# A change to a kernel

A Trainium2 kernel in Tile. Each change is traced through the code before it is run; then its result is given, and at the end why.

## The inputs

From the reference program:

~~~python
D_MODEL = 1024
BATCH = 1
SEQ = 512
DEPTH = 2
DEC_BATCH = 8
DEC_SEQ = 8
PAST_LEN = 4096
PAGE_SIZE = 128
N_META = 16
N_MIXERS = 2
N_LAYERS_A = (DEPTH + 1) // 2
N_LAYERS_B = DEPTH // 2
S5_WIDTH = D_MODEL
S5_GROUP = 16
S5_GROUPS = S5_WIDTH // S5_GROUP
S5_STATE = 64
RG_WIDTH = D_MODEL
RG_BLOCKS = 4
RG_BLOCK = RG_WIDTH // RG_BLOCKS
RG_CONV = 4
RG_C = 8.0
FF_WIDTH = 2816
FF_CONV = 3
DN_ALPHA = (2 * DEPTH) ** 0.25
DN_BETA = (8 * DEPTH) ** -0.25
LN_EPS = 1e-5
kernel_name = "s5_rglru_convffn_deepnorm_meta_step"
~~~

The reference program's inputs, by name, type and shape:

~~~text
x_prompt: float32 [1, 512, 1024]
x_sample: float32 [8, 8, 1024]
state_s5_re: float32 [1, 8, 64, 64]
state_s5_im: float32 [1, 8, 64, 64]
state_rg_h: float32 [1, 8, 1024]
state_rg_conv: float32 [1, 8, 3, 1024]
state_ffn_conv: float32 [2, 8, 2, 5632]
meta_tokens: float32 [16, 1024]
s5_w_in: float32 [1, 1024, 1024]
s5_lam_re: float32 [1, 64, 64]
s5_lam_im: float32 [1, 64, 64]
s5_log_step: float32 [1, 64]
s5_b_re: float32 [1, 64, 64, 16]
s5_b_im: float32 [1, 64, 64, 16]
s5_c_re: float32 [1, 64, 16, 64]
s5_c_im: float32 [1, 64, 16, 64]
s5_d: float32 [1, 1024]
s5_w_out: float32 [1, 1024, 2048]
rg_w_in: float32 [1, 1024, 2048]
rg_conv_w: float32 [1, 4, 1024]
rg_conv_b: float32 [1, 1024]
rg_w_gates: float32 [1, 4, 256, 512]
rg_b_gates: float32 [1, 2048]
rg_lam: float32 [1, 1024]
rg_w_out: float32 [1, 1024, 1024]
ffn_w_up: float32 [2, 1024, 5632]
ffn_conv_w: float32 [2, 3, 5632]
ffn_conv_b: float32 [2, 5632]
ffn_w_down: float32 [2, 2816, 1024]
ln_g: float32 [2, 2, 1024]
ln_b: float32 [2, 2, 1024]
~~~

## The kernel

This version passes the check below. Parts that the changes do not touch are left out, as marked.

~~~python
import math
from contextlib import ExitStack
import concourse.bass as bass
import concourse.tile as tile
from concourse import mybir
from concourse.masks import make_identity
F32 = mybir.dt.float32
F32R = mybir.dt.float32r
I32 = mybir.dt.int32
AF = mybir.ActivationFunctionType
ALU = mybir.AluOpType
P = 128
NT = 592
TP = 528
HALF = 296
C0 = 216
DM = 8
FT = 22
NP = 32
CH = 8
NK = 74
KP = 66
ALPHA = 4.0 ** 0.25
EPS = 1e-5
MAGIC = 1.5 * 2.0 ** 23
GROUPS = ((0, 8), (8, 15), (15, 22))
AHEAD = (8, 15)
NQ = 4
NG = 2 * NQ
SHARED = (2, 5, 7)
CENTER = 4
PJ0 = 5
S5_COLS = dict(lre=(0, 32), lim=(32, 64), ls=(64, 96), dsk=(96, 104), sre=(104, 360), sim=(360, 616),
               sst=(616, 1128))
S5_N0, S5_N = 104, 1128
SM_COLS = dict(fcw=(0, 264), fcb=(264, 352), rcw=(352, 384), rcb=(384, 392), bg=(392, 408), lam=(408, 416),
               lng=(416, 448), lnb=(448, 480), h0=(480, 544), rhist=(544, 736))
SM_N = 736
def ffn_keys(l):
    keys = []
    up = lambda q: [("up", l, q), ("up", l, q + FT)]
    done = 0
    for g, (k0, k1) in enumerate(GROUPS):
        while done < min(k1 + 1, FT):
            keys += up(done)
            done += 1
        keys += [("down", l, g, m) for m in range(DM)]
    return keys
def rg_keys():
    x = lambda n: [("rgin", DM + 2 * n), ("rgin", DM + 2 * n + 1)] if n < 4 else []
    gate = lambda n: [("rgin", 2 * n), ("rgin", 2 * n + 1)] if n < 4 else []
    keys = x(0) + x(1) + gate(0) + [("rgg", 0)]
    for n in range(1, 4):
        keys += x(n + 1) + [("rgg", n)] + gate(n)
    return keys + [("rgout", m) for m in range(DM)]
def trunk(tc, x, xn, s5p, s5bc, smp, fhist, w5i, w5o, wri, wrg, wro, wup, wdn, o_y, o_s5, o_rgh, o_rgc, o_ffc):
    nc = tc.nc
    V, G, A, T = nc.vector, nc.gpsimd, nc.scalar, nc.tensor
    with ExitStack() as ctx:
        cst = ctx.enter_context(tc.tile_pool(name="cst", bufs=1))
        wp = ctx.enter_context(tc.tile_pool(name="wp", bufs=1))
        hlp = ctx.enter_context(tc.tile_pool(name="hlp", bufs=1))
        rp = ctx.enter_context(tc.tile_pool(name="rp", bufs=1))
        RES = [rp.tile([P, NT], F32, name=f"res{m}") for m in range(DM)]
        pp = ctx.enter_context(tc.tile_pool(name="pp", bufs=1, space=bass.MemoryType.PSUM))
        order = [0, 1, 2, 3]
        def psum(i=None):
            i = order[0] if i is None else i
            order.remove(i)
            order.append(i)
            return pp.tile([P, 1024], F32, tag=f"mm{i}", name="mm")
# ... lines 72 to 92 left out
        at = {"load": 0, "hi": 0, "conv": 0, "get": 0}
        def load(to):
            while at["load"] < min(to, len(keys)):
                src, kk = source(keys[at["load"]])
                t = wp.tile([P, 8, P], F32, tag="wraw", name="wraw", bufs=3)
                nc.sync.dma_start(t[:, 0:kk, :], src)
                raw[at["load"]] = (t, kk)
                at["load"] += 1
        def convert_hi(to):
            while at["hi"] < min(to, len(keys)):
                t, kk = raw[at["hi"]]
                hi = wp.tile([P, 8, P], F32R, tag="whi", name="whi", bufs=4)
                A.activation(hi[:, 0:kk, :], t[:, 0:kk, :], AF.Copy)
                ready[at["hi"]] = [hi, None]
                at["hi"] += 1
        def convert_lo(to, eng=V):
            while at["conv"] < min(to, len(keys)):
                t, kk = raw.pop(at["conv"])
                hi = ready[at["conv"]][0]
                lo = wp.tile([P, 8, P], F32R, tag="wlo", name="wlo", bufs=4)
                eng.tensor_tensor(lo[:, 0:kk, :], t[:, 0:kk, :], hi[:, 0:kk, :].bitcast(F32), op=ALU.subtract)
                ready[at["conv"]][1] = lo
                at["conv"] += 1
        def pump(load_to, conv_to, eng=V):
            load(load_to)
            while at["conv"] < min(conv_to, len(keys)):
                convert_hi(at["conv"] + 1)
                convert_lo(at["conv"] + 1, eng)
        def weights(key, ahead=True, eng=V):
            i = at["get"]
            assert keys[i] == key, (keys[i], key)
            at["get"] += 1
            if ahead:
                pump(i + 5, i + 3, eng)
            return ready.pop(i)
        def mm3(out, w, k, xh, xl, start, stop):
            hi, lo = w
            T.matmul(out, hi[:, k, :], xh, start=start, stop=False)
            T.matmul(out, hi[:, k, :], xl, start=False, stop=False)
            T.matmul(out, lo[:, k, :], xh, start=False, stop=stop)
        def part(ps, w, srcs, cols, k0=0, k1=None, first=True, last=True, wk=0):
            k1 = len(srcs) if k1 is None else k1
            into(ps[:, C0 + cols[0]:C0 + cols[1]], w, srcs, cols, k0, k1, first, last, wk)
        def into(out, w, srcs, cols, k0, k1, first, last, wk=0):
            c0, c1 = cols
            for k in range(k0, k1):
                xh, xl = srcs[k]
                mm3(out, w, wk + k, xh[:, c0:c1], xl[:, c0:c1], first and k == k0, last and k == k1 - 1)
        def split(src, hi, lo, scols=slice(0, NT)):
            A.activation(hi[:, scols], src[:, scols], AF.Copy)
            V.tensor_tensor(lo[:, scols], src[:, scols], hi[:, scols].bitcast(F32), op=ALU.subtract)
        ident = cst.tile([P, P], F32, name="ident")
        make_identity(nc, ident)
        ones = cst.tile([P, P], F32, name="ones")
        V.memset(ones, 1.0 / 1024.0)
        sm = cst.tile([P, SM_N], F32, name="sm")
# ... lines 149 to 156 left out
        def hlpair():
            return (hlp.tile([P, NT], F32R, tag="hl", name="hi", bufs=16),
                    hlp.tile([P, NT], F32R, tag="hl", name="lo", bufs=16))
        def expm1_steps(pool, src, shape, name, both=True):
            def t(tag, dt=F32):
                return pool.tile(shape, dt, tag=f"ex_{tag}_{shape[1]}", name=f"{name}_{tag}")
# ... lines 163 to 181 left out
            ex = pool.tile(shape, F32, name=f"{name}_ex")
# ... lines 183 to 190 left out
            res = pool.tile(shape, F32, name=f"{name}_em1")
# ... lines 192 to 194 left out
        def expm1(*args):
            g = expm1_steps(*args)
            while True:
                try:
                    next(g)
                except StopIteration as end:
                    return end.value
        FULL = ((0, HALF), (HALF, NT))
        HX = [hlpair() for _ in range(DM)]
        GY, GL, GW = [None] * DM, {}, {}
        def glu_part(m, h, k1, ahead=True):
            if m not in GW:
                GW[m] = (weights(("s5out", m), ahead), weights(("s5out", m + DM), ahead))
            ps, k0 = GL.pop((m, h), None) or (psum(), 0)
            c0, c1 = FULL[h]
            for i, w in enumerate(GW[m]):
                for k in range(k0, k1):
                    mm3(ps[:, 512 * i:512 * i + HALF], w, k, GY[k][0][:, c0:c1], GY[k][1][:, c0:c1], k == 0, k == DM - 1)
            GL[m, h] = ps, k1
        with ExitStack() as c5:
            dp = c5.enter_context(tc.tile_pool(name="dp", bufs=1, space=bass.MemoryType.DRAM))
            s5 = c5.enter_context(tc.tile_pool(name="s5", bufs=1))
            sp0 = s5.tile([P, S5_N0], F32, name="sp0")
            nc.sync.dma_start(sp0, s5p[:, 0:S5_N0])
            sp1 = s5.tile([P, 2, NP, 8], F32, name="sp1")
            bB = s5.tile([P, DM, 2, NQ * 16], F32, name="bB")
            col = lambda n: sp0[:, S5_COLS[n][0]:S5_COLS[n][1]]
            lre, lim, ls, dsk = col("lre"), col("lim"), col("ls"), col("dsk")
            sb = s5.tile([P, 2 * CH - 1, 16], F32, name="lagsb")
            G.memset(sb[:, 0:CH - 1, :], 0.0)
            diag = s5.tile([P, 16], F32, name="diag")
# ... lines 226 to 228 left out
            bsts = [s5.tile([P, 2, NQ, 32], F32, name=f"bst{b}") for b in range(2)]
            for t in bsts:
                G.memset(t, 0.0)
            sel_a, sel_b = (s5.tile([P, NQ, 16, CH], F32, name=f"sel{n}") for n in range(2))
# ... lines 233 to 240 left out
            apr, api, nai = (s5.tile([P, NP, CH + 1], F32, name=f"ap{n}") for n in range(3))
            G.memset(apr[:, :, 0:1], 1.0)
            G.memset(api[:, :, 0:1], 0.0)
            def wide():
                return s5.tile([P, 2, HALF], F32, tag="t", name="t", bufs=4)
            stage = [RES[k] if k < 4 else wide().rearrange("p a t -> p (a t)") for k in range(DM)]
            def split_x(k, h):
                c = slice(HALF * h, HALF * h + HALF)
                nc.sync.dma_start(stage[k][:, c], x[k, :, c])
                A.activation(HX[k][0][:, c], stage[k][:, c], AF.Copy)
                V.tensor_tensor(HX[k][1][:, c], stage[k][:, c], HX[k][0][:, c].bitcast(F32), op=ALU.subtract)
            S = [P, NP]
            cnt = [0]
            def small(shape=None, dt=F32):
                cnt[0] += 1
                if shape is not None:
                    return s5.tile(shape, dt, name=f"pv{cnt[0]}")
                n, slots = cnt[0], NT // NP
                v = RES[DM - 1 - n // slots][:, NP * (n % slots):NP * (n % slots) + NP]
                return v if dt == F32 else v.bitcast(dt)
# ... lines 261 to 264 left out
            def tt(a, b, op, out):
                V.tensor_tensor(out, a, b, op=op)
            def parameters():
# ... lines 268 to 305 left out
                def cmul(a, n, o0):
                    shape = [P, NP, n]
                    ar, ai = (v[:, :, a:a + 1].to_broadcast(shape) for v in (apr, api))
                    xr, xi = (v[:, :, 1:1 + n] for v in (apr, api))
                    outr, outi = (v[:, :, o0:o0 + n] for v in (apr, api))
                    t = tc_[:, :, 0:n]
                    yield tt(ai, xi, ALU.mult, t)
                    yield tt(ar, xr, ALU.mult, outr)
                    yield tt(outr, t, ALU.subtract, outr)
                    yield tt(ai, xr, ALU.mult, t)
                    yield tt(ar, xi, ALU.mult, outi)
                    yield tt(outi, t, ALU.add, outi)
# ... lines 318 to 320 left out
                for r_, t in enumerate((apr, api)):
                    A.activation(apw[:, :, r_], t[:, :, 0:CH].rearrange("p (q i) j -> p q i j", i=NQ), AF.Copy)
                ph1, ph2, ph4 = small(None, I32), small(None, I32), small(None, I32)
                yield V.tensor_scalar(ph1, r, 2.0 ** 31 / math.pi, 2147483520.0, op0=ALU.mult, op1=ALU.min)
# ... lines 325 to 337 left out
                yield tt(nr, lim, ALU.mult, t0)
                yield tt(qi, t0, ALU.subtract, qi)
                yield tt(qi, den, ALU.mult, qi)
                yield V.tensor_scalar(nai, api, -1.0, None, op0=ALU.mult)
# ... lines 342 to 344 left out
            bb = s5.tile([P, DM, 2, NQ, 16], F32, name="bb")
            bT = bB.rearrange("p q a c -> p q (a c)")
            aT = s5.tile([P, DM // 2, P], F32, name="aT")
            apw = RES[4][:, 0:512].rearrange("p (q r i j) -> p q r i j", q=DM, r=2, i=NQ)
            def bbar(a0, a1):
                n = a1 - a0
                shape = [P, n, NQ, 16]
                t = wide()
                t1, t2 = (t[:, i, 0:64 * n].rearrange("p (q i h) -> p q i h", q=n, h=16) for i in range(2))
                qv = [v[:, NQ * a0:NQ * a1].rearrange("p (q i) -> p q i", i=NQ)[:, :, :, None].to_broadcast(shape)
                      for v in (qr, qi)]
                br, bi = (bB[:, a0:a1, a].rearrange("p q (i h) -> p q i h", h=16) for a in range(2))
                for (a, b, op), r in zip(((br, bi, ALU.subtract), (bi, br, ALU.add)), range(2)):
                    V.tensor_tensor(t1, a, qv[0], op=ALU.mult)
                    V.tensor_tensor(t2, b, qv[1], op=ALU.mult)
                    V.tensor_tensor(bb[:, a0:a1, r], t1, t2, op=op)
            sm8 = s5.tile([P, 2, NP, 8], F32, name="sm8")
            m8b = m8[:, :, None].to_broadcast([P, NP, 8])
            hold = s5.tile([P, NP, 2, 9], F32, name="hold")
            sxt = [s5.tile([P, 2, NQ, NK + 1], F32, name=f"sx{b}") for b in range(2)]
            for t in sxt:
                G.memset(t[:, :, :, 0:1], 0.0)
            U, XW, CC, BST, VV, BT, TOE = {}, {}, {}, {}, {}, {}, {}
            UT, UD, GD, PJ, PH, D0, ST = {}, {}, {}, {}, {}, {}, {}
            def by_group(dram):
                return dram.rearrange("c t -> (c t)").rearrange("(g p k) -> p g k", g=NG, k=NK)
            def project(m, h):
                if h == 0:
                    UT[m] = (weights(("s5in", m), False), s5.tile([P, NT], F32, tag="ut", name="ut", bufs=2))
                w, ut = UT[m]
                c0, c1 = FULL[h]
                ps = psum(3 if m < PJ0 and h else 0)[:, 0:HALF]
                for k in range(DM):
                    mm3(ps, w, k, HX[k][0][:, c0:c1], HX[k][1][:, c0:c1], k == 0, k == DM - 1)
                PJ[m, h] = ps
            def projected(m, h):
                c0, c1 = FULL[h]
                A.activation(UT[m][1][:, c0:c1], PJ.pop((m, h)), AF.Copy)
                if h == 1:
                    UD[m] = dp.tile([P, NT], F32, name=f"ud{m}")
                    nc.scalar.dma_start(UD[m], UT[m][1])
            def fetch_u(q):
                U[q] = s5.tile([P, NG, NK], F32, tag="u", name="u", bufs=3)
                nc.sync.dma_start(U[q], by_group(UD.pop(q)))
            def phases(a):
                n2 = 2 * NQ
                ph = s5.tile([P, NK, n2], I32, tag="ph", name="ph")
                V.tensor_copy(ph[:, 0, :], ph8[:, n2 * a:n2 * a + n2])
                n = 1
                while n < KP:
                    w = min(n, KP - n)
                    V.tensor_tensor(ph[:, n:n + w, :], ph[:, 0:w, :], ph[:, n - 1:n, :].to_broadcast([P, w, n2]),
                                    op=ALU.add)
                    n += w
                V.tensor_copy(ph[:, KP:NK, :], ph[:, 0:1, :].to_broadcast([P, NK - KP, n2]))
                pc = s5.tile([P, NK, n2], I32, tag="t", name="pc", bufs=4)
                V.tensor_tensor(pc.rearrange("p k q -> p (k q)"), ph.rearrange("p k q -> p (k q)"),
                                quarter.to_broadcast([P, NK * n2]), op=ALU.add)
                PH[a] = ph, pc
            def tables(a):
                for t, c in zip(PH.pop(a), (HALF, 0)):
                    for i in range(2):
                        A.activation(RES[2 * a + i][:, c:c + HALF].rearrange("p (q k) -> p q k", q=NQ),
                                     t[:, :, NQ * i:NQ * i + NQ].rearrange("p k i -> p i k"), AF.Sin,
                                     scale=2 * math.pi / 2.0 ** 32)
            def fetch_c(q):
                CC[q] = s5.tile([P, 256], F32, tag="bc", name="bc", bufs=2)
                nc.sync.dma_start(CC[q], s5bc[q, :, 128:384])
            def assemble(q):
                cc = CC[q].rearrange("p (a i g h) -> p a i g h", a=2, g=2, h=16)
                c = s5.tile([P, 2, NQ, 16], F32, tag="cq", name="cq", bufs=2)
                bst = bsts[q % 2]
                for g in range(2):
                    rows = slice(64 * g, 64 * g + 64)
                    A.activation(c[rows, 0], cc[rows, g, :, g, :], AF.Copy)
                    A.activation(c[rows, 1], cc[rows, 1 - g, :, g, :], AF.Copy, scale=-1.0)
                    for r in range(2):
                        A.activation(bst[rows, r, :, 16 * g:16 * g + 16], bb[rows, q, r], AF.Copy)
                CC[q] = c
            def turn(dst, srcs):
                pt = psum(2)
                for n, s_ in enumerate(srcs):
                    T.transpose(pt[:, n * P:(n + 1) * P], s_, ident)
                n = len(srcs)
                A.activation(dst, pt[:, 0:n * P].rearrange("p (n s) -> p n s", n=n), AF.Copy)
            def turn_b(a0, a1):
                turn(bT[:, a0:a1], [bb[:, q].rearrange("p r i h -> p (r i h)") for q in range(a0, a1)])
            def flip_b(q):
                BT[q] = s5.tile([P, 3, NQ * P], F32, tag="bt", name="bt")
                pt = psum(0).rearrange("p (r c) -> p r c", r=2)
                for i in range(NQ):
                    for r in range(2):
                        rows = slice(64 * r, 64 * r + 64)
                        T.matmul(pt[:, r, i * P:(i + 1) * P], sel_b[rows, i].rearrange("p h j -> p (h j)"),
                                 bT[rows, q, :], start=True, stop=True)
                A.activation(BT[q][:, 0:2], pt, AF.Copy)
                A.activation(BT[q][:, 2], pt[:, 1], AF.Copy, scale=-1.0)
            def spread(q):
                XW[q] = pt = psum(2).rearrange("p (r c) -> p r c", r=2)
                for i in range(NQ):
                    for r in range(2):
                        rows = slice(32 * (q % 2 * 2 + r), 32 * (q % 2 * 2 + r) + 32)
                        T.matmul(pt[:, r, i * P:(i + 1) * P], sel_a[rows, i].rearrange("p h j -> p (h j)"),
                                 aT[rows, q // 2, :], start=True, stop=True)
            def operators(q):
                b3, pt = BT.pop(q), XW[q]
                XW[q] = s5.tile([P, 2, 2, NQ * P], F32, tag="xw", name="xw")
                for r, part in enumerate((b3[:, 0:2], b3[:, 0:3:2])):
                    V.tensor_tensor(XW[q][:, r], part, pt[:, r:r + 1, :].to_broadcast([P, 2, NQ * P]), op=ALU.mult)
            def carries(q):
                c = CC[q]
                VV[q] = v = s5.tile([P, 4, NQ, CH, 16], F32, tag="v", name="v", bufs=2)
                sh = [P, NQ, CH, 16]
                for m, (a, b) in enumerate(((0, apr), (1, api), (0, nai), (1, apr))):
                    G.tensor_tensor(v[:, m], c[:, a, :, None, :].to_broadcast(sh),
                                    b[:, NQ * q:NQ * q + NQ, 1:CH + 1, None].to_broadcast(sh), op=ALU.mult)
            def lags(q):
                v, c, bst = VV[q], CC.pop(q), bsts[q % 2]
                pl = psum(2)
                for n in range(2):
                    for i in range(NQ):
                        T.matmul(pl[32 * i:32 * i + 32, 0:16], bst[:, n, i, :], c[:, n, i, :], start=n == 0, stop=n == 1)
                for n in range(4):
                    for i in range(NQ):
                        T.matmul(pl[32 * i:32 * i + 32, 16:P], bst[:, n // 2, i, :],
                                 v[:, n, i, 0:CH - 1, :].rearrange("p d h -> p (d h)"), start=n == 0, stop=n == 3)
                BST[q] = pl
            def windows(q):
                pl = BST.pop(q)
                A.activation(sb[:, CH:2 * CH - 1, :].rearrange("p d h -> p (d h)"), pl[:, 16:P], AF.Copy)
                V.scalar_tensor_tensor(sb[:, CH - 1, :], diag, dsk[:, q:q + 1], pl[:, 0:16],
                                       op0=ALU.mult, op1=ALU.add)
                TOE[q] = dp.tile([NG, P, P], F32, name=f"td{q}")
                src = bass.AP(tensor=sb.tensor, offset=sb.offset, ap=[sb.ap[0], [16, CH], [1, P]])
                nc.sync.dma_start(TOE[q].rearrange("g (h j) c -> (g h) j c", j=CH), src)
            def fetch_lags(q):
                lagged = s5.tile([P, NG, P], F32, tag="lagged", name="lagged", bufs=2)
                nc.sync.dma_start(lagged, TOE[q].rearrange("g p c -> p g c"))
                TOE[q] = lagged
            def decays(q):
                d0 = s5.tile([P, NQ, NK], F32, tag="d0", name="d0")
                A.activation(d0, m8[:, NQ * q:NQ * q + NQ, None].to_broadcast([P, NQ, NK]), AF.Copy)
                G.memset(d0[:, :, 0:1], 0.0)
                G.memset(d0[:, :, KP:NK], 0.0)
                D0[q] = d0
            def states(q):
                u, x_ = U[q], XW.pop(q)
                pb, pt = [], psum(1)
                for n, terms in enumerate(((x_[:, 0, 0], x_[:, 1, 1]), (x_[:, 1, 0], x_[:, 0, 1]))):
                    ps = pt[:, 512 * n:512 * n + HALF]
                    for i in range(NQ):
                        for t, w in enumerate(terms):
                            for g in range(2):
                                T.matmul(ps[64 * g:64 * g + 64, NK * i:NK * i + NK],
                                         w[:, P * i + 64 * g:P * i + 64 * g + 64], u[:, 2 * i + g, :],
                                         start=t == 0, stop=t == 1)
                    pb.append(ps)
                ST[q] = pb
            both = [P, 2, HALF]
            def scans(q):
                cs_ = RES[q].rearrange("p (a t) -> p a t", a=2)
                a, b = (v[:, None, :].to_broadcast(both) for v in ST.pop(q))
                m1, m2 = wide(), wide()
                V.tensor_tensor(m1, a, cs_, op=ALU.mult)
                V.tensor_tensor(m2, b, cs_, op=ALU.mult)
                V.tensor_tensor(m1[:, 0], m1[:, 0], m2[:, 1], op=ALU.add)
                V.tensor_tensor(m1[:, 1], m2[:, 0], m1[:, 1], op=ALU.subtract)
                v = m1.rearrange("p a (q k) -> p a q k", q=NQ)[:, :, :, KP:NK]
                V.tensor_tensor(v, v, sm8[:, :, NQ * q:NQ * q + NQ, :], op=ALU.add)
                d0 = D0.pop(q).rearrange("p q k -> p (q k)")
                for r in range(2):
                    V.tensor_tensor_scan(m1[:, r], d0, m1[:, r], 0.0, ALU.mult, ALU.add)
                ST[q] = m1, m2
            def turned(q):
                cs_ = RES[q].rearrange("p (a t) -> p a t", a=2)
                m1, m2 = ST.pop(q)
                m3 = wide()
                V.tensor_tensor(m2, m1[:, 0:1].to_broadcast(both), cs_, op=ALU.mult)
                V.tensor_tensor(m3, m1[:, 1:2].to_broadcast(both), cs_, op=ALU.mult)
                sx = sxt[q % 2]
                quad = lambda t: t.rearrange("p (q k) -> p q k", q=NQ)
                V.tensor_tensor(sx[:, 0, :, 1:NK + 1], quad(m2[:, 0]), quad(m3[:, 1]), op=ALU.subtract)
                V.tensor_tensor(sx[:, 1, :, 1:NK + 1], quad(m2[:, 1]), quad(m3[:, 0]), op=ALU.add)
            def ends(q):
                sx, n = sxt[q % 2], slice(NQ * q, NQ * q + NQ)
                A.activation(hold[:, n].rearrange("p n r s -> p r n s"), sx[:, :, :, KP:NK + 1], AF.Copy)
                A.activation(sx[:, :, :, KP:NK], sp1[:, :, n, :], AF.Copy)
            def outputs(q):
                v, toe, u, sx = VV.pop(q), TOE.pop(q), U.pop(q), sxt[q % 2]
                gu = s5.tile([P, NG, NK], F32, tag="gu", name="gu", bufs=2)
                pt = psum(3)
                ps = [pt[:, 512 * g:512 * g + HALF] for g in range(2)]
                at_ = lambda g, i: ps[g][:, NK * i:NK * i + NK]
                for i in range(NQ):
# ... lines 539 to 550 left out
                GD[q] = dp.tile([P, NT], F32, name=f"gd{q}")
                nc.scalar.dma_start(by_group(GD[q]), gu)
            def fetch_gy(q):
                gd = by_group(GD.pop(q)).rearrange("(j h) g k -> g h j k", j=CH)
                for g in range(NG):
                    (nc.sync, nc.scalar)[g % 2].dma_start(RES[q][16 * g:16 * g + 16, :].rearrange("p (j k) -> p j k", j=CH), gd[g])
            def run(f, q, *a):
                if 0 <= q < DM:
                    f(q, *a)
            def residual(m0, m1):
                for m in range(m0, m1):
                    nc.sync.dma_start(RES[m], xn[m])
            def split_gy(q, eng=V):
                GY[q] = hlpair()
                gy = RES[q].rearrange("p (j k) -> p k j", j=CH)
                hi, lo = (t.rearrange("p (k j) -> p k j", j=CH) for t in GY[q])
                A.activation(hi, gy, AF.Copy)
                eng.tensor_tensor(lo, gy, hi.bitcast(F32), op=ALU.subtract)
            ahead = parameters()
            def some(n):
                for _ in range(n):
                    next(ahead, None)
            def convert_next():
                convert_hi(at["conv"] + 1)
                convert_lo(at["conv"] + 1)
            proj = [(m, h) for m in range(PJ0, DM) for h in (0, 1)]
            def project_next():
                if proj:
                    project(*proj[0])
            def projected_next():
                if proj:
                    projected(*proj.pop(0))
            with tc.manual_schedule():
                some(24)
                for k in range(DM):
                    split_x(k, 0)
                    if k == 0:
                        load(1)
                        convert_next()
                    some(2)
                    if k == 3:
                        load(2)
                project(0, 0)
                convert_next()
                for k in range(DM):
                    split_x(k, 1)
                    some(3)
                nc.sync.dma_start(bB, s5bc[:, :, 0:128].rearrange("q p (a c) -> p q a c", a=2))
                nc.sync.dma_start(sp1, s5p[:, S5_COLS["sre"][0]:S5_COLS["sim"][1]].rearrange(
                    "p (r n s) -> p r n s", r=2, s=8))
                load(3)
                fetch_c(0)
                fetch_c(1)
                load(4)
                projected(0, 0)
                project(0, 1)
                convert_next()
                projected(0, 1)
                load(5)
                project(1, 0)
                projected(1, 0)
                some(40)
                project(1, 1)
                convert_next()
                projected(1, 1)
                some(200)
                bbar(0, 2)
                project(2, 0)
                turn(aT, [apw[:, 2 * n:2 * n + 2].rearrange("p q r i j -> p (q r i j)") for n in range(DM // 2)])
                projected(2, 0)
                turn_b(0, 2)
                convert_next()
                load(6)
                project(2, 1)
                projected(2, 1)
                phases(0)
                flip_b(0)
                spread(0)
                operators(0)
                project(3, 0)
                projected(3, 0)
                fetch_u(0)
                fetch_u(1)
                tables(0)
                assemble(0)
                G.tensor_tensor(sm8[:, 0], sp1[:, 0], m8b, op=ALU.mult)
                G.tensor_tensor(sm8[:, 1], sp1[:, 1], m8b, op=ALU.mult)
                carries(0)
                decays(0)
                project(3, 1)
                projected(3, 1)
                nc.sync.dma_start(sm, smp)
                fetch_c(2)
                convert_next()
                bbar(2, 5)
                flip_b(1)
                assemble(1)
                turn_b(2, 5)
                project(4, 0)
                projected(4, 0)
                project(4, 1)
                projected(4, 1)
                for s in range(DM):
                    last = s == DM - 1
                    if s:
                        run(fetch_u, s + 1)
                        run(fetch_c, s + 2)
                    load(min(at["conv"] + 3, 12))
                    states(s)
                    scans(s)
                    if last:
                        lags(s)
                        windows(s)
                    else:
                        project_next()
                        spread(s + 1)
                        operators(s + 1)
                        projected_next()
                    run(ends, s - 1)
                    run(outputs, s - 1)
                    run(fetch_gy, s - 2)
                    turned(s)
                    if not last:
                        run(carries, s + 1)
                        lags(s)
                        windows(s)
                    fetch_lags(s)
                    if at["conv"] < 12:
                        convert_next()
                    if s == 0:
                        phases(1)
                        tables(1)
                        phases(2)
                        tables(2)
                        bbar(5, 8)
                        phases(3)
                        tables(3)
                        turn_b(5, 8)
                    run(flip_b, s + 2)
                    run(assemble, s + 2)
                    run(decays, s + 1)
                    project_next()
                    projected_next()
                    run(split_gy, s - 3)
                    if s == 6:
                        GL[0, 0] = psum(0), 0
                        glu_part(0, 0, 4, False)
                a, b = DM - 2, DM - 1
                if at["conv"] < 12:
                    convert_next()
                glu_part(0, 0, 5, False)
                GL[0, 1] = psum(1), 0
                glu_part(0, 1, 5, False)
                ends(b)
                split_gy(a - 1)
                fetch_gy(a)
                residual(0, 4)
                outputs(b)
                load(15)
                GL[1, 0] = psum(2), 0
                glu_part(1, 0, 6, False)
                glu_part(0, 0, 6, False)
                glu_part(0, 1, 6, False)
                fetch_gy(b)
                split_gy(a)
                GL[1, 1] = psum(3), 0
                glu_part(1, 1, 6, False)
                for m in range(2):
                    for h in range(2):
                        glu_part(m, h, b, False)
                st = s5.tile([P, NP, 2, 9], F32, tag="gu", name="st", bufs=2)
# ... lines 722 to 725 left out
                residual(4, 7)
                split_gy(b)
                residual(7, 8)
        wk = ctx.enter_context(tc.tile_pool(name="wk", bufs=1))
        def tmp():
            return wk.tile([P, NT], F32, tag="tmp", name="tmp", bufs=11)
        def hltiles():
            return [(wk.tile([P, NT], F32R, tag="hb", name="hi", bufs=16),
                     wk.tile([P, NT], F32R, tag="hb", name="lo", bufs=16)) for _ in range(DM)]
        def stat(tag):
            return wk.tile([P, NT], F32, tag=tag, name=tag)
        class Norm:
            def __init__(self, i, scale=1.0):
                self.i, self.eps = i, scale * EPS
                self.s1, self.s2, self.last, self.rest = stat("s1"), stat("s2"), None, i > 0
            def add(self, m, c):
                cs_ = slice(*c)
                z = RES[m][:, cs_]
                if m == 0:
                    A.activation(self.s2[:, cs_], z, AF.Square)
# ... lines 746 to 753 left out
            def mean(self, c):
                self.total(self.pst[:, 0:c[1] - c[0]], self.s1, RES[DM - 1], c)
            def square(self, c):
                self.total(self.pst[:, 512:512 + c[1] - c[0]], self.s2, self.last, c)
            def total(self, out, s, last, c):
                cs_ = slice(*c)
                rest = c[1] == NT and self.rest
                T.matmul(out, ones, s[:, cs_], start=True, stop=not rest)
                if rest:
                    T.matmul(out, ones, last[:, cs_], start=False, stop=True)
# ... lines 764 to 779 left out
                def center(n):
                    for m in left[:n]:
                        V.tensor_tensor(RES[m][:, cs_], RES[m][:, cs_], mu, op=ALU.subtract)
                    del left[:n]
# ... lines 784 to 809 left out
            def low(self, m, c, hl):
                cs_ = slice(*c)
                hi, lo = hl[m]
                V.scalar_tensor_tensor(lo[:, cs_], RES[m][:, cs_], lnb[:, self.i, m:m + 1], hi[:, cs_].bitcast(F32),
                                       op0=ALU.add, op1=ALU.subtract)
            def applied(self, c, hl, out, between=None):
                for m in range(DM + 1):
                    if m < DM:
                        self.apply(m, c, hl, out)
                    if m and hl is not None:
                        self.low(m - 1, c, hl)
                    for f in (between or {}).get(m, ()):
                        f()
            def offsets(self, c0):
                for m in range(DM):
                    z = RES[m][:, c0:NT]
                    later.append((z, lnb[:, self.i, m:m + 1]))
        later = []
        def catch_up(n):
            for z, bm in later[:n]:
                G.tensor_scalar(z, z, bm, None, op0=ALU.add)
            del later[:n]
        def skewed(ms, prod, evac, norm, cols, hl, nxt, n, cuts, plan, slots=None, out=None, tail=4):
# ... lines 833 to 839 left out
            def pair(i, h):
                if slots is not None and i < 2:
                    ps = psum()
                    for j in (0, 1):
                        slots[end[i + 2 * j], h] = ps[:, 512 * j:512 * j + cols[h][1] - cols[h][0]]
# ... lines 845 to 867 left out
                def second(i):
                    evac(end[i], 1)
                    if tail == 4 and i == 1:
                        prod(end[3], 1, 0, n)
# ... lines 872 to 903 left out
        def whole(slots, m, cols):
            ps = psum()
            for h, (c0, c1) in enumerate(cols):
                slots[m, h] = ps[:, C0 + c0:C0 + c1]
            slots[m, None] = ps[:, C0 + cols[0][0]:C0 + cols[1][1]]
        scr = cst.tile([P, 1], F32, name="scr")
        V.memset(scr, 1.0)
        def convert(to, eng=V):
            convert_hi(to)
            convert_lo(to, eng)
        norm = Norm(0, 4.0)
        def glu_prod(m, h, k0, k1, ahead=True):
            if (m, h) == (1, 0):
                pump(16, 14)
            glu_part(m, h, k1, ahead)
        def glu_evac(m, h):
            ps = GL.pop((m, h))[0]
            cs_ = slice(HALF * h, HALF * h + HALF)
            t = tmp()
            A.activation(t[:, cs_], ps[:, 512:512 + HALF], AF.Tanh, scale=0.5)
            V.scalar_tensor_tensor(t[:, cs_], t[:, cs_], 1.0, ps[:, 0:HALF], op0=ALU.add, op1=ALU.mult)
            V.scalar_tensor_tensor(RES[m][:, cs_], RES[m][:, cs_], 2.0 * ALPHA, t[:, cs_], op0=ALU.mult, op1=ALU.add)
            norm.add(m, FULL[h])
# ... lines 927 to 932 left out
        def ffn(l, *args):
            with tc.tile_pool(name=f"ff{l}", bufs=1) as fp:
                return ffn_in(fp, l, *args)
        def ffn_in(fp, l, HL, u0, d0, i_norm, hl_out, opened, nxt, out):
            uc = ((u0, HALF), (HALF, NT))
            dc = ((d0, HALF), (HALF, NT))
            hist = fp.tile([P, 2 * FT, 8, 2], F32, name="hist")
# ... lines 940 to 942 left out
            th = fp.tile([P, 2 * FT, 8], F32, name="th")
# ... lines 944 to 947 left out
            stg = fp.tile([P, 2 * FT, 9, 2], F32, name="stg")
            acts = {}
            ups = dict(zip((0, FT, 1), opened))
            def conv(m):
                ps, _ = ups.pop(m)
                X = lambda a, b: ps[:, C0 + a:C0 + b]
# ... lines 954 to 967 left out
            def finish_pair(q, av):
                ag = conv(q + FT)
                A.activation(ag[:, d0:NT], ag[:, d0:NT], AF.Gelu_apprx_tanh)
                V.tensor_tensor(av[:, d0:NT], av[:, d0:NT], ag[:, d0:NT], op=ALU.mult)
                if q in AHEAD:
                    pair = tuple(fp.tile([P, NT], F32R, tag="act", name="act", bufs=4) for _ in range(2))
                else:
                    pair = hlpair()
                split(av, *pair, slice(d0, NT))
                acts[q] = pair
            def up_pair(q):
                for m in (q, q + FT):
                    if m not in ups:
                        ups[m] = (psum(), weights(("up", l, m)))
                        for c in uc:
                            part(*ups[m], HL, c)
                    if m == q:
                        av = conv(m)
                finish_pair(q, av)
            norm = Norm(i_norm)
            done = 0
            for g, (k0, k1) in enumerate(GROUPS):
# ... lines 990 to 996 left out
                def prod(m, h, k0, k1, ahead=True, src=src, g=g, held=held, slots=slots, n=n):
                    if m not in held:
                        held[m] = weights(("down", l, g, m), ahead)
                    into(slots[m, h], held[m], src, dc[h], k0, k1, k0 == 0, k1 == n)
                def evac(m, h=None, g=g, slots=slots):
                    c0, c1 = dc[h] if h is not None else (d0, NT)
                    z = RES[m][:, c0:c1]
                    X = slots.pop((m, h))
                    if g == 0:
                        V.scalar_tensor_tensor(z, z, ALPHA, X, op0=ALU.mult, op1=ALU.add)
                    else:
                        V.tensor_tensor(z, X, z, op=ALU.add)
                    if g == len(GROUPS) - 1:
                        norm.add(m, dc[h])
# ... lines 1011 to 1031 left out
        PLAN = {"late": lambda: convert_hi(at["conv"] + 2),
# ... lines 1033 to 1036 left out
        sc = lambda name, n: wk.tile([P, n], F32, name=name)
        al, em, uu, l1, e1 = sc("al", DM), None, sc("uu", DM), sc("l1", DM), sc("e1", DM)
        V.tensor_scalar(al, lam, -1.0, None, op0=ALU.mult)
        V.tensor_tensor(uu, al, lam, op=ALU.min)
# ... lines 1041 to 1045 left out
        V.scalar_tensor_tensor(uu, ey, 1.0, uu, op0=ALU.add, op1=ALU.mult)
        V.tensor_tensor(uu, uu, ey, op=ALU.add)
        V.tensor_tensor(l1, l1, uu, op=ALU.add)
        V.tensor_scalar(al, al, 0.0, None, op0=ALU.max)
        V.tensor_tensor(l1, l1, al, op=ALU.add)
        V.tensor_scalar(sp2, l1, 2.0, None, op0=ALU.mult)
        V.tensor_scalar(sp4, l1, -4.0, None, op0=ALU.mult)
        bgh = sc("bgh", 2 * DM)
        V.tensor_scalar(bgh, bg, 0.5, None, op0=ALU.mult)
        rh = smc("rhist").rearrange("p (m s k) -> p m s k", s=8, k=3)
        hc = wk.tile([P, DM, 8, 3], F32, name="hc")
# ... lines 1057 to 1063 left out
        rgc = wk.tile([P, DM, 9, 3], F32, name="rgc")
        rgh = wk.tile([P, DM, 9], F32, name="rgh")
        rgs = ExitStack()
        rg = rgs.enter_context(tc.tile_pool(name="rg", bufs=1))
        YH, XC, GT = [], {}, {}
        gcols = ((U1, HALF), (HALF, NT))
        def rg_x(m, ps):
            X = lambda a, b: ps[:, C0 + a:C0 + b]
            w = [rcw[:, m, k:k + 1] for k in range(4)]
            xc = rg.tile([P, NT], F32, tag="xc", name="xc", bufs=4)
# ... lines 1074 to 1083 left out
            hi = rg.tile([P, NT], F32R, tag="xs", name="xhi", bufs=8)
            lo = rg.tile([P, NT], F32R, tag="xs", name="xlo", bufs=8)
            split(xc, hi, lo)
            XC[m] = (xc, hi, lo)
        def rg_gate(m, ps):
            gt = rg.tile([P, NT], F32, tag="gt", name="gt", bufs=3)
            A.activation(gt[:, U1:NT], ps[:, C0 + U1:C0 + NT], AF.Gelu_apprx_tanh)
            GT[m] = gt
        def rg_lru(n):
# ... lines 1093 to 1095 left out
            for m in (2 * n, 2 * n + 1):
# ... lines 1097 to 1121 left out
                ini = wk.tile([P, 8], F32, tag="ini", name="ini", bufs=2)
# ... lines 1123 to 1129 left out
        def rg_out(n, hs):
            for m, t in zip((2 * n, 2 * n + 1), hs):
                (V if n else G).tensor_tensor(t[:, U1:NT], t[:, U1:NT], GT[m][:, U1:NT], op=ALU.mult)
                yh, yl = hlpair()
                split(t, yh, yl, slice(U1, NT))
                YH.append((yh, yl))
        first = dict(zip((DM, DM + 1, DM + 2), opened))
        def rg_pair(n, base, cols, done):
            for m in (2 * n, 2 * n + 1) if n < 4 else ():
                if base + m in first:
                    ps, _ = first.pop(base + m)
                else:
                    ps, w = psum(), weights(("rgin", base + m))
                    for c in cols:
                        part(ps, w, HL2, c)
                done(m, ps)
# ... lines 1146 to 1156 left out
        held, slots = {}, {}
        def ro_prod(m, h, k0, k1, ahead=True):
            if m not in held:
                held[m] = weights(("rgout", m), ahead)
            into(slots[m, h], held[m], YH, gcols[h], k0, k1, k0 == 0, k1 == DM)
        def ro_evac(m, h):
            c0, c1 = gcols[h]
            z = RES[m][:, c0:c1]
            V.scalar_tensor_tensor(z, z, ALPHA, slots.pop((m, h)), op0=ALU.mult, op1=ALU.add)
            norm.add(m, gcols[h])
# ... lines 1167 to 1181 left out
        def out_tile(m, c):
            n = c[1] - c[0]
            if m % 2 == 0:
                pairs[m // 2, c] = tmp()[:, 0:2 * n].rearrange("p (m t) -> p m t", m=2)
            return pairs[m // 2, c][:, m % 2]
        def store_out(m, c):
            nc.sync.dma_start(o_y[m - 1:m + 1, :, c[0] - 16:c[1] - 16].rearrange("m p t -> p m t"),
                              pairs.pop((m // 2, c)))
        ffn(1, HL3, U1, 16, 3, False, opened, (), out_tile)
def kernel(**inputs):
# ... lines 1192 to 1195 left out
    E = 1024
# ... lines 1197 to 1199 left out
    def tiled(w):
        k, m = w.shape
        return w.reshape(k // P, P, m // P, P).transpose(2, 1, 0, 3)
    def state(v):
        return v.reshape(NP, P, -1).transpose(1, 0, 2).reshape(P, -1)
    def stacked(re, im):
        return np.concatenate([re, im], 1).transpose(1, 0, 2)
# ... lines 1207 to 1218 left out
    def chan(v):
        v = v.reshape(v.shape[:-1] + (-1, P))
        return np.moveaxis(v, -1, 0)
# ... lines 1222 to 1242 left out
    for n, v in ins.items():
        v = np.ascontiguousarray(v)
        arrays[f"in_{n}"] = v
        args.append(nc.dram_tensor(f"in_{n}", v.shape, mybir.dt.from_np(v.dtype), kind="ExternalInput").ap())
    for n, s in outs.items():
        args.append(nc.dram_tensor(n, s, F32, kind="ExternalOutput").ap())
# ... lines 1249 to 1252 left out
    s5 = r["o_s5"].reshape(2, 64, 2 * NP, 9).transpose(0, 3, 2, 1)
# ... lines 1254 to 1261 left out
~~~

## The check

Each version is built for the chip and then run in the instruction-level simulator with its race detector on. The run must end, and the outputs must be finite and agree with the reference within bounds. A version can fail by a data race, a semaphore race, a deadlock, NaN or inf, wrong values, a read of memory that it has not written, or a refusal by the build. The simulator fills memory that was never written with NaN and refuses most reads of bytes that still belong to an earlier tile. Tile gives a tile its slot at its first write; tiles of one tag take their slots in the order in which the code first writes them, while other ready work may be reordered; a deadlock over slots is found when the kernel is built.

## Change 1, to the kernel above

~~~diff
--- before.py
+++ after.py
@@ -29,7 +29,6 @@
 NG = 2 * NQ
 SHARED = (2, 5, 7)
 CENTER = 4
-PJ0 = 5
 S5_COLS = dict(lre=(0, 32), lim=(32, 64), ls=(64, 96), dsk=(96, 104), sre=(104, 360), sim=(360, 616),
                sst=(616, 1128))
 S5_N0, S5_N = 104, 1128
@@ -365,7 +364,7 @@
             for t in sxt:
                 G.memset(t[:, :, :, 0:1], 0.0)
             U, XW, CC, BST, VV, BT, TOE = {}, {}, {}, {}, {}, {}, {}
-            UT, UD, GD, PJ, PH, D0, ST = {}, {}, {}, {}, {}, {}, {}
+            UT, UD, GD, PJ, PH, D0, ST, FL = {}, {}, {}, {}, {}, {}, {}, {}
             def by_group(dram):
                 return dram.rearrange("c t -> (c t)").rearrange("(g p k) -> p g k", g=NG, k=NK)
             def project(m, h):
@@ -373,7 +372,7 @@
                     UT[m] = (weights(("s5in", m), False), s5.tile([P, NT], F32, tag="ut", name="ut", bufs=2))
                 w, ut = UT[m]
                 c0, c1 = FULL[h]
-                ps = psum(3 if m < PJ0 and h else 0)[:, 0:HALF]
+                ps = psum(3 if h else 0)[:, 0:HALF]
                 for k in range(DM):
                     mm3(ps, w, k, HX[k][0][:, c0:c1], HX[k][1][:, c0:c1], k == 0, k == DM - 1)
                 PJ[m, h] = ps
@@ -437,6 +436,9 @@
                         rows = slice(64 * r, 64 * r + 64)
                         T.matmul(pt[:, r, i * P:(i + 1) * P], sel_b[rows, i].rearrange("p h j -> p (h j)"),
                                  bT[rows, q, :], start=True, stop=True)
+                FL[q] = pt
+            def flipped(q):
+                pt = FL.pop(q)
                 A.activation(BT[q][:, 0:2], pt, AF.Copy)
                 A.activation(BT[q][:, 2], pt[:, 1], AF.Copy, scale=-1.0)
             def spread(q):
@@ -560,12 +562,18 @@
             def residual(m0, m1):
                 for m in range(m0, m1):
                     nc.sync.dma_start(RES[m], xn[m])
-            def split_gy(q, eng=V):
+            def gy_views(q):
+                return RES[q].rearrange("p (j k) -> p k j", j=CH), [t.rearrange("p (k j) -> p k j", j=CH) for t in GY[q]]
+            def gy_hi(q):
                 GY[q] = hlpair()
-                gy = RES[q].rearrange("p (j k) -> p k j", j=CH)
-                hi, lo = (t.rearrange("p (k j) -> p k j", j=CH) for t in GY[q])
+                gy, (hi, lo) = gy_views(q)
                 A.activation(hi, gy, AF.Copy)
-                eng.tensor_tensor(lo, gy, hi.bitcast(F32), op=ALU.subtract)
+            def gy_lo(q):
+                gy, (hi, lo) = gy_views(q)
+                V.tensor_tensor(lo, gy, hi.bitcast(F32), op=ALU.subtract)
+            def split_gy(q):
+                gy_hi(q)
+                gy_lo(q)
             ahead = parameters()
             def some(n):
                 for _ in range(n):
@@ -573,13 +581,9 @@
             def convert_next():
                 convert_hi(at["conv"] + 1)
                 convert_lo(at["conv"] + 1)
-            proj = [(m, h) for m in range(PJ0, DM) for h in (0, 1)]
-            def project_next():
-                if proj:
-                    project(*proj[0])
-            def projected_next():
-                if proj:
-                    projected(*proj.pop(0))
+            def projection(m, h):
+                project(m, h)
+                projected(m, h)
             with tc.manual_schedule():
                 some(24)
                 for k in range(DM):
@@ -596,107 +600,114 @@
                     split_x(k, 1)
                     some(3)
                 nc.sync.dma_start(bB, s5bc[:, :, 0:128].rearrange("q p (a c) -> p q a c", a=2))
+                load(3)
                 nc.sync.dma_start(sp1, s5p[:, S5_COLS["sre"][0]:S5_COLS["sim"][1]].rearrange(
                     "p (r n s) -> p r n s", r=2, s=8))
-                load(3)
-                fetch_c(0)
-                fetch_c(1)
                 load(4)
                 projected(0, 0)
                 project(0, 1)
                 convert_next()
+                fetch_c(0)
+                fetch_c(1)
+                load(5)
                 projected(0, 1)
-                load(5)
-                project(1, 0)
-                projected(1, 0)
-                some(40)
-                project(1, 1)
+                some(15)
+                projection(1, 0)
+                some(10)
+                projection(1, 1)
                 convert_next()
-                projected(1, 1)
+                load(6)
                 some(200)
                 bbar(0, 2)
-                project(2, 0)
+                projection(2, 0)
                 turn(aT, [apw[:, 2 * n:2 * n + 2].rearrange("p q r i j -> p (q r i j)") for n in range(DM // 2)])
-                projected(2, 0)
                 turn_b(0, 2)
                 convert_next()
-                load(6)
-                project(2, 1)
-                projected(2, 1)
+                load(7)
                 phases(0)
+                projection(2, 1)
                 flip_b(0)
+                flipped(0)
                 spread(0)
                 operators(0)
-                project(3, 0)
-                projected(3, 0)
                 fetch_u(0)
-                fetch_u(1)
                 tables(0)
+                projection(3, 0)
+                convert_next()
+                load(8)
                 assemble(0)
+                carries(0)
                 G.tensor_tensor(sm8[:, 0], sp1[:, 0], m8b, op=ALU.mult)
                 G.tensor_tensor(sm8[:, 1], sp1[:, 1], m8b, op=ALU.mult)
-                carries(0)
                 decays(0)
-                project(3, 1)
-                projected(3, 1)
+                projection(3, 1)
+                convert_next()
+                flip_b(1)
+                flipped(1)
+                bbar(2, 5)
+                assemble(1)
+                fetch_c(2)
                 nc.sync.dma_start(sm, smp)
-                fetch_c(2)
-                convert_next()
-                bbar(2, 5)
-                flip_b(1)
-                assemble(1)
+                projection(4, 0)
                 turn_b(2, 5)
-                project(4, 0)
-                projected(4, 0)
-                project(4, 1)
-                projected(4, 1)
+                projection(4, 1)
                 for s in range(DM):
                     last = s == DM - 1
-                    if s:
-                        run(fetch_u, s + 1)
-                        run(fetch_c, s + 2)
+                    run(ends, s - 1)
+                    run(fetch_u, s + 1)
+                    run(fetch_c, s + 3)
                     load(min(at["conv"] + 3, 12))
+                    if s + 1 < DM and s:
+                        flipped(s + 1)
+                    if at["conv"] < 12:
+                        convert_hi(at["conv"] + 1)
+                    run(assemble, s + 2)
+                    run(gy_hi, s - 3)
                     states(s)
                     scans(s)
                     if last:
                         lags(s)
                         windows(s)
                     else:
-                        project_next()
                         spread(s + 1)
                         operators(s + 1)
-                        projected_next()
-                    run(ends, s - 1)
+                    if s == 0:
+                        projection(5, 0)
+                        projection(5, 1)
+                    if s == 1:
+                        projection(7, 0)
                     run(outputs, s - 1)
                     run(fetch_gy, s - 2)
                     turned(s)
+                    run(decays, s + 1)
                     if not last:
                         run(carries, s + 1)
                         lags(s)
                         windows(s)
                     fetch_lags(s)
+                    run(flip_b, s + 2)
                     if at["conv"] < 12:
-                        convert_next()
+                        convert_lo(at["hi"])
                     if s == 0:
                         phases(1)
                         tables(1)
+                        convert_next()
+                        projection(6, 0)
+                        bbar(5, 8)
                         phases(2)
                         tables(2)
-                        bbar(5, 8)
+                        projection(6, 1)
+                        turn_b(5, 8)
                         phases(3)
                         tables(3)
-                        turn_b(5, 8)
-                    run(flip_b, s + 2)
-                    run(assemble, s + 2)
-                    run(decays, s + 1)
-                    project_next()
-                    projected_next()
-                    run(split_gy, s - 3)
+                    if s == 1:
+                        projection(7, 1)
+                    run(gy_lo, s - 3)
                     if s == 6:
                         GL[0, 0] = psum(0), 0
                         glu_part(0, 0, 4, False)
                 a, b = DM - 2, DM - 1
-                if at["conv"] < 12:
+                while at["conv"] < 12:
                     convert_next()
                 glu_part(0, 0, 5, False)
                 GL[0, 1] = psum(1), 0
~~~

### Trace

1. The hunks, in order.
 - `PJ0` is removed, and `project` takes `psum(3 if h else 0)` for every m (tags mm0, mm3).
 - `flip_b` now stops after its matmuls with `FL[q] = pt`. The new `flipped(q)` does the two ACT copies into `BT[q]` (mm0, tag "bt").
 - `split_gy` becomes `gy_hi` (ACT) and `gy_lo` (V), tag "hl".
 - `project_next`/`projected_next` are replaced by `projection`.
 - The prologue moves `load`, `fetch_c`, `fetch_u`, the conversions and `bbar`.
 - In the s loop, `ends`, `fetch_c(s+3)`, `flipped(s+1)`, `convert_hi`, `assemble(s+2)` and `gy_hi` go to the top. `decays` and `flip_b(s+2)` come before the phases, and projections 5, 6 and 7 sit at s=0 and s=1 (tags "bc", "cq", "u", `bsts`, `sxt`).
 - The last `if` becomes `while at["conv"] < 12`.

2. Names. `PJ0` was used in `project` and `proj`, and both uses are gone. `FL` is added to the dict line with eight braces for eight names. `split_gy(q)` loses `eng`, and the printed calls pass only q. These close.

3. Weight rings. Is a slot wanted before it is free? "wraw" has 3 slots.
 - Conversions before the loop number 7 (indices 0 to 6), and `load(8)` fetches index 7 after index 4 is converted.
 - At s=0 `load(10)` fetches 8 and 9. Index 9 takes the slot of 6, already converted.
 - "whi"/"wlo" have 4 slots. Index 7 at s=0 takes the slot of index 3, last read by `projection(3, 1)`. Index 8 takes the slot of index 4, read by `projection(4, 1)`.
 - At s=1 index 9 follows `projection(5, 1)`, at s=2 index 10 follows `projection(6, 1)`, and at s=3 index 11 follows `projection(7, 1)`. `convert_lo(at["hi"])` pairs each time.
 The rings close, and the final `while` finds 12 already done.

4. U and C fetches. `run(fetch_u, s + 1)` at s=0 fetches U[1], whose UD[1] was written by `projected(1, 1)`. UD[5], UD[6] and UD[7] are complete by the end of s=1 and are fetched at s=4, 5 and 6. "u" has 3 slots, and s-1, s and s+1 live together. "bc" has 2 slots: `fetch_c(3)` at s=0 takes the slot of C 1, read by `assemble(1)`; `fetch_c(4)` at s=1 takes that of C 2, read by `assemble(2)` at s=0. This holds in code order.

5. `assemble(s + 2)` at the top of iteration s. It makes `c` from tag "cq", `bufs=2`, and writes `bst = bsts[q % 2]`. At s=0, q=2: the cq ring holds c(0) and c(1), and `bsts[2 % 2]` is `bsts[0]`.
 Who last reads c(0) and the bb[0] contents of `bsts[0]`? `lags(0)` does, by `v, c, bst = VV[q], CC.pop(q), bsts[q % 2]` and matmuls on `bst[:, n, i, :]` and `c[:, n, i, :]`. In the new order `lags(0)` comes after `turned(0)` and `carries(1)`, so after `assemble(2)`. The removed arrangement ran `assemble(s + 2)` after `lags(s)`.

6. Consequences of step 5, two edges.
 - The first write of c(2), `A.activation(c[rows, 0], ...)`, needs the slot of c(0), which is released only by `lags(0)`.
 - `bsts` are two fixed tiles, not a ring. `lags(0)` reads `bsts[0]` after `assemble(2)` writes it in code order, so its matmuls wait for `A.activation(bst[rows, r, :, 16 * g:...], bb[rows, q, r], AF.Copy)` with q=2.
 On ACT, which the Trainium skill calls a strict FIFO, those copies stand behind the c(2) write. So c(2) waits for `lags(0)`, `lags(0)` waits for the bst copies, and the copies wait behind c(2). That is a cycle.

7. Could a reordered ACT stream break it? The code sits inside `tc.manual_schedule()`, whose name suggests code order, though its rules are not given. If the bst copies were hoisted ahead of c(2), `lags(0)` would multiply bb[2] by c(0) in place of bb[0]. TOE[0], and the output it feeds, would then be finite but wrong. No order makes it correct, because the read follows the overwrite in the code.

8. `flip_b` without its copies. Does mm0 remain held? mm0 is one slot (`bufs=1`, tag `mm{i}`). At s=0 `run(flip_b, s + 2)` writes FL[2] into mm0. The guard `if s + 1 < DM and s: flipped(s + 1)` reads it first at s=1. Between them, in `if s == 0:`, stands `projection(6, 0)`, whose `psum(0)` tile has mm0 as its tag.
 Its first matmul waits for the release of FL[2], which needs the ACT copies of `flipped(2)`. On ACT those come after the copy of `projected(6, 0)`, which reads what that same matmul writes. This is a second cycle in code order, broken only if `flipped(2)` is hoisted.
 The others escape: `projection(5, 0)` precedes `flip_b(2)`, `projection(7, 0)` at s=1 follows `flipped(2)` and precedes `flip_b(3)`, and 5, 6 and 7 with h=1 use mm3. `psum(0)` at s=6 follows `flipped(7)`.

9. Remaining moves.
 - Tag "bt" has one slot: BT[2] is first written in `flipped(2)`, after `operators(1)` has read BT[1].
 - `decays(s + 1)` after `scans(s)` takes d0 once D0[s] is read.
 - `ends(s - 1)` follows `turned(s - 1)` and precedes `outputs(s - 1)`, as `sx` needs.
 - `gy_hi(0)` at s=3 takes "hl" slots of HX, last read by `projection(7, 1)` at s=1, and RES[0] was fetched at s=2.
 - `bbar(5, 8)` now precedes `tables(2)`; the `parameters` lines are partly left out.
 No new fault appears here.

10. Weighing. Steps 6 and 8 give two wait cycles at s=0, both over slots, which the build should detect. Step 6 is met first, and it has no correct outcome on any order; its only alternative is wrong values from `bsts[0]`. The expected first failure is a deadlock at build, with wrong values as the less likely form.

Verdict before the run: it deadlocks (chance of passing: 3 in 100).

### Result

The version deadlocked.

~~~text
DeadlockException: Deadlock detected!
Tile cq_775 (needed by I-776, InstActivation from kernel.py::418) is waiting for a slot of tag 'cq' (without tag= or offset=, a tile's tag is its name) of pool 's5' (bufs=2); all of that tag's slots are held by cq_622, cq_693.
If the tiles on a line above must be live at the same time, raise bufs= for their tag or give some of them another tag.
  line 1260, in kernel: with tile.TileContext(nc) as tc:
~~~

## Trying a fix

Steps 5 and 6 found it. The message's waiting tile `cq_775` is c(2), first written on ACT; `cq_622` and `cq_693` are c(0) and c(1), filling `bufs=2`. `assemble(s + 2)` must follow `lags(s)`. Step 8's mm0 cycle needs `flip_b(2)` after `projection(6, 0)`.

~~~diff
--- before.py
+++ after.py
@@ -662,5 +662,4 @@
                     if at["conv"] < 12:
                         convert_hi(at["conv"] + 1)
-                    run(assemble, s + 2)
                     run(gy_hi, s - 3)
                     states(s)
@@ -686,5 +685,5 @@
                         windows(s)
                     fetch_lags(s)
-                    run(flip_b, s + 2)
+                    run(assemble, s + 2)
                     if at["conv"] < 12:
                         convert_lo(at["hi"])
@@ -701,4 +700,5 @@
                         phases(3)
                         tables(3)
+                    run(flip_b, s + 2)
                     if s == 1:
                         projection(7, 1)
~~~

`lags(s)` now reads c(s) and `bsts[s % 2]` before `assemble(s + 2)` takes either, while `fetch_c(4)` still follows `assemble(2)`. FL[2] takes mm0 only after `projected(6, 0)` has freed it, and `flipped(2)` follows with no other mm0 user between. No tile grows. The weight, "u", "bt" and "t" rings close in a recount. What remains is a fault in left-out lines, such as parameter views in RES or the release of mm3 by `outputs`. Chance of passing: 88 in 100.

The patched version passed the check.

The pass confirms that the two moves together remove the reported deadlock and leave no other that the build finds; the patched version was not run on a chip. The patch cures the fault. It gives up the early place of `assemble(s + 2)` and puts `flip_b(s + 2)` behind the phase work again. Neither move was tested alone, so the run does not show that the mm0 move was needed. Calling `flipped(2)` before `projection(6, 0)`, with the guard at s=1 changed to match, is another place to mend.

## Why change 1 failed

The deciding rule is the code's: two "cq" slots and two `bsts` buffers allow a third `assemble` only after the first one's `lags`. Before the change, `run(assemble, s + 2)` stood after `lags(s)` in the same trip, which kept both the slot and the fixed buffer safe.

The mm0 hold follows a like rule: with one slot, a tile's last reader must be able to run before the next tile's first write. Here, in code order, `flipped(2)` stands on ACT behind the copy of `projected(6, 0)`, which needs that write. Before the change, `flip_b` made its own ACT copies, so its mm0 tile was not carried into the next trip.

On a chip. The build stops while the instructions are being ordered, so no program exists and nothing reaches a chip.

The trace in hindsight. The forecast was right. Step 6 decided it, resting on step 5's order of `assemble(2)` before `lags(0)`.

Step 8's mm0 cycle is a real second hold in the printed order. The patched version lacks it, but it was not run alone, and the deadlock message does not name it.

Step 7 guessed from the name `manual_schedule` that code order is kept; the message is consistent with that but does not prove it. Step 9's `bbar(5, 8)` remark touches `parameters`, partly left out. The patched version leaves that move in place and passes.

To carry over. When a producer is moved earlier in a software-pipelined loop, count its tag's slots and any alternating fixed buffers against the last reader of the tile two trips back, and check that this reader can run without waiting for the new write. For a fixed buffer the reader must also stand before the write in the code, or it reads the new contents. Make the slot check too when a PSUM tile's evacuation is split off from its matmuls and put into a later trip.
